# A change to a kernel

A Trainium2 kernel in raw Bass. Each change is traced through the code before it is run; then its result is given, and at the end why.

## The inputs

From the reference program:

~~~python
D_MODEL = 1024
BATCH = 1
SEQ = 256
DEPTH = 2
CTX_LEN = 256
GRID_W = 64
EPS = 1e-6
MLA_HEADS = 4
MLA_Q_RANK = 256
MLA_KV_RANK = 128
MLA_NOPE = 64
MLA_ROPE = 32
MLA_V = 64
ROPE_BASE = 10000.0
Q_BLOCK = 128
NA_HEADS = 4
NA_DIM = 64
NA_KR = 8
NA_KC = 16
ML_HEADS = 4
ML_QK = 64
ML_V = 128
ML_CHUNK = 128
N_EXPERTS = 16
D_EXPERT = 1024
EC_FACTOR = 2
MLA_W = MLA_HEADS * MLA_V
NA_W = NA_HEADS * NA_DIM
ML_W = ML_HEADS * ML_V
IN_SIZES = (MLA_Q_RANK, MLA_KV_RANK, MLA_ROPE,
            NA_W, NA_W, NA_W,
            ML_HEADS * ML_QK, ML_HEADS * ML_QK, ML_W, ML_W, 4 * ML_HEADS,
            3 * D_MODEL)
D_IN = sum(IN_SIZES)
kernel_name = 'hybrid_mla_natten_mlstm_ecmoe_diffusion'
_drawn_inputs = setup_inputs
def setup_inputs(seed: int = 0) -> dict:
    key = jax.random.key(seed)
    ks = iter(jax.random.split(key, 32))
    nrm = lambda shape, scale: jax.random.normal(next(ks), shape, jnp.float32) * scale
    L, D = DEPTH, D_MODEL
    f_bias = jnp.linspace(3.0, 6.0, ML_HEADS)
    gate_base = jnp.concatenate([jnp.zeros(ML_HEADS), f_bias, jnp.zeros(ML_HEADS), f_bias])
    return {
        'x': nrm((BATCH, SEQ, D), 1.0),
        'c': nrm((BATCH, D), 1.0),
        'ctx': nrm((BATCH, CTX_LEN, D), 1.0),
        'c_ctx': nrm((D,), 1.0),
        'w_mod': nrm((L, D, 6 * D), 0.5 * D ** -0.5),
        'b_mod': nrm((L, 6 * D), 0.02),
        'g_pre1': 1.0 + nrm((L, D), 0.02),
        'g_post1': 1.0 + nrm((L, D), 0.02),
        'g_pre2': 1.0 + nrm((L, D), 0.02),
        'g_post2': 1.0 + nrm((L, D), 0.02),
        'w_in': nrm((L, D, D_IN), D ** -0.5),
        'g_q': 1.0 + nrm((L, MLA_Q_RANK), 0.02),
        'g_kv': 1.0 + nrm((L, MLA_KV_RANK), 0.02),
        'w_uq': nrm((L, MLA_Q_RANK, MLA_HEADS, MLA_NOPE + MLA_ROPE), MLA_Q_RANK ** -0.5),
        'w_ukv': nrm((L, MLA_KV_RANK, MLA_HEADS, MLA_NOPE + MLA_V), MLA_KV_RANK ** -0.5),
        'rpb': nrm((L, NA_HEADS, 2 * NA_KR - 1, 2 * NA_KC - 1), 0.1),
        'b_ml_gates': gate_base + nrm((L, 4 * ML_HEADS), 0.1),
        'g_ml': 1.0 + nrm((L, ML_W), 0.02),
        'w_br_mla': nrm((L, MLA_W, D), MLA_W ** -0.5),
        'w_br_na': nrm((L, NA_W, D), NA_W ** -0.5),
        'w_br_ml': nrm((L, ML_W, D), ML_W ** -0.5),
        'w_out': nrm((L, D, D), D ** -0.5),
        'w_router': nrm((L, D, N_EXPERTS), D ** -0.5),
        'w_e1': nrm((L, N_EXPERTS, D, D_EXPERT), D ** -0.5),
        'w_e3': nrm((L, N_EXPERTS, D, D_EXPERT), D ** -0.5),
        'w_e2': nrm((L, N_EXPERTS, D_EXPERT, D), D_EXPERT ** -0.5),
    }
def setup_inputs(seed=0):
    import zlib
    import numpy as np
    out = dict(_drawn_inputs(seed))
    spreads = {}
    factors = {'g_post2': 3.091, 'g_q': 7.716, 'g_kv': 2.715, 'rpb': 5.281}
    for name, (base, spread) in spreads.items():
        noise = np.random.default_rng([zlib.crc32(name.encode()), seed]).standard_normal(out[name].shape)
        drawn = base * np.exp(spread * noise) if base else spread * noise
        out[name] = jnp.asarray(drawn.astype(out[name].dtype))
    for name, factor in factors.items():
        out[name] = (out[name] * factor).astype(out[name].dtype)
    return out
~~~

## The kernel

This version passes the check below. Parts that the changes do not touch are left out, as marked.

~~~python
from contextlib import ExitStack
import numpy as np
import concourse.bass as bass
from concourse import mybir
F32 = mybir.dt.float32
ALU = mybir.AluOpType
ACT = mybir.ActivationFunctionType
AX = mybir.AxisListType
P = 128
D = 1024
KD = D // P
CTX = 256
# ... lines 13 to 209 left out
def backbone(nc, x, c, ctx, c_ctx, w_mod, b_mod, g_pre1, g_post1, g_pre2, g_post2, w_in, g_q, g_kv, w_uq, w_ukv,
             rpb, b_ml_gates, g_ml, w_br_mla, w_br_na, w_br_ml, w_out, w_router, w_e1, w_e3, w_e2, rope, out):
    with ExitStack() as stack:
# ... lines 213 to 215 left out
        def sem(name):
            if name not in sems:
                sems[name] = stack.enter_context(nc.semaphore(name))
            return sems[name]
# ... lines 220 to 242 left out
        vrow = sb("vrow", P)
        vcol = sb("vcol", 32)
# ... lines 245 to 348 left out
        ps = stack.enter_context(nc.psum_tensor("ps", [P, 8, 512], F32))
# ... lines 350 to 366 left out
        small = sem("small_loaded")
# ... lines 368 to 494 left out
            def own(ins):
                done[0] += 1
                ins.then_inc(sem("pool_own"), 1)
                pool.wait_ge(sem("pool_own"), done[0])
# ... lines 499 to 717 left out
                        ks = slice(4 * kh, 4 * kh + 4)
                        sc = modT[:, l, SC2 // 2, :, 2 * (SC2 % 2) + kh, s:s + 1]
                        sh = modT[:, l, SH2 // 2, :, 2 * (SH2 % 2) + kh, s:s + 1]
                        own(pool.tensor_tensor(wrs[:, s, ks, :], wrt[:, ks, :], sc.to_broadcast([P, 4, 2 * N_EXP]), ALU.mult))
                        own(pool.tensor_tensor(wsh[:, s, ks, :], wrt[:, ks, 0:N_EXP], sh.to_broadcast([P, 4, N_EXP]), ALU.mult))
                pool.nop().then_inc(sem("router_scaled"), 1)
            for l, L in enumerate(layers):
                if l:
                    gate_sums_made(l)
                router_weights(l)
                for g in range(GROUPS):
                    pool.wait_ge(sem("hot_ready"), before("hot_ready", l) + 2 * L.ns * (g + 1))
                    if g:
                        pool.wait_ge(sem("gt_tr"), before("gt_tr", l) + g)
                    for si in range(L.ns):
                        for c2 in range(2):
                            g_ = aff[:, c2 * L.ns + si, GROUP * g:GROUP * (g + 1)].rearrange("p (e j) -> p e j", j=1)
                            own(pool.tensor_tensor(Sgs[l][:, si, c2, :].rearrange("p (e j) -> p e j", e=GROUP),
                                                   hots[l][:, si, c2, :].rearrange("p (e j) -> p e j", e=GROUP),
                                                   g_.to_broadcast([P, GROUP, CAP]), ALU.mult))
                    pool.nop().then_inc(sem("weighted"), 1)
                    if g == 0:
                        pool.wait_ge(used, expert_load(l, 3, 0, 3) + 1 if l else expert_load(l, 2, 0, 3) + 1)
                        pool.memset(Ya[:, 4 - L.nt:4, :], 0.0).then_inc(sem("ya_added"), 1)
                if l == 0:
                    consts_again()
                    params_again()
                    gates_weights(1)
                    rope_weights(1)
                    v_ones(1)
                    rel_bias(1)
        @block.tensor
        def _(pe):
            taken = [0]
            def next_slot():
                n = taken[0]
                taken[0] += 1
                pe.wait_ge(landed(n), 16 * USE[n])
                return w_slot(n)
            def transpose(o, i, n):
                return pe.transpose(o, i, ident[0:n, 0:n])
            def keep_busy(n, cols):
                for _ in range(n):
                    pe.matmul(ps[:, 1, 0:cols], ident[:, :], X[:, 3, 0:cols], start=True, stop=True)
            def keep_warm(n, b):
                for _ in range(n):
                    pe.matmul(ps[:, b, 256:512], ident[:, :], X[:, 3, 0:256], start=False, stop=True, skip_group_check=True)
            def keep_clock(n, b):
                for _ in range(n):
                    pe.matmul(ps[:, b, 0:P], ident[:, :], ident[:, :], start=True, stop=True)
            def first_mod(q, k):
                w = next_slot()[:, 0:D].rearrange("p (j n) -> p j n", j=4)
                for j in range(4):
                    mm = pe.matmul(ps[32 * j:32 * j + 32, 5 + q, 0:256], cT[:, k, :], w[:, j, :], start=k == 0, stop=k == KD - 1,
                                   skip_group_check=True)
                mm.then_inc(used, 1)
            def mods_done(l, u):
                mods = mods_summed(l, u - 2) + mods_summed(l, u - 1)
                if mods:
                    o, k = mods[-1]
                    pe.wait_ge(sem("mod_part"), KD * (o - 1) + k + 1)
                taken[0] += len(mods)
                return len(mods)
            def mod_sum(o, acc):
                pe.wait_ge(sem("mod_part"), KD * o)
                pe.wait_ge(sem("mod_row"), o)
                streams = mod_streams(o)
                for s in streams:
                    for j in range(4):
                        mm = pe.matmul(ps[32 * j:32 * j + 32, 6, :], pick[:, s, :], acc[s][:, 512 * j:512 * j + 512],
                                       start=s == streams[0], stop=s == 1, skip_group_check=True)
                mm.then_inc(sem("mod_summed"), 1)
            def merge_mods(l, u):
                if u == 7:
                    mod_turn(FIRST_GROUP[l])
                for o, first in SUMMED[l].items():
                    if u == first + KD:
                        mod_sum(o, mod_acc)
                    if u == first + KD + 2:
                        mod_turn(o)
# ... lines 798 to 803 stand in the diff
                    mm = transpose(ps[:, 7, 128 * i:128 * i + 128], mod_tmp[:, 128 * b:128 * b + 128], P)
                mm.then_inc(sem(FIRST_DONE[q] + "mod_tr"), 1)
            def mod_turn(o):
                l, g = MOD_GROUPS[o]
                src = mod_tmp[:, :] if g == 0 else gate_row(l, g)
                pe.wait_ge(sem("mod_row"), o + 1)
                if o:
                    pe.wait_ge(sem("mod_col"), o)
                for b in range(4):
                    cols = slice(128 * b, 128 * b + 128) if g == 0 else paired(b)
                    mm = transpose(ps[:, 7, 128 * b:128 * b + 128], src[:, cols], P)
                mm.then_inc(sem("mod_tr"), 1)
            def first_turn(t):
                pe.wait_ge(sem("n1_xn"), t + 1)
                for b in range(2):
                    if t >= 2:
                        pe.wait_ge(sem("raw_ctx"), 2 * (t - 2) + b + 1)
                    for i in range(4):
                        mm = transpose(ps[:, 2 * (t % 2) + b, P * i:P * i + P], xn1[:, t, (4 * b + i) * P:(4 * b + i + 1) * P], P)
                    mm.then_inc(sem("n1_tr"), 1)
            pj = [0]
            slot_done = [0]
            def first_mods(step):
                ks = FIRST_SUMMED[l][step]
                if ks:
                    pe.wait_ge(sem("mod_part"), KD * (FIRST_GROUP[l] - 1) + ks[-1] + 1)
                    taken[0] += len(ks)
                    slot_done[0] += len(ks)
            def project(l, name, o, pairs, release=False):
                i = pj_index(l, name)
                assert i == pj[0]
                pj[0] += 1
                if BANK_USED_BY[i] is not None:
                    pe.wait_ge(sem("proj_taken"), BANK_USED_BY[i] + 1)
                for k, (a, b) in enumerate(pairs):
                    mm = pe.matmul(o(ps[:, PROJECTION_BANK[i], :]), a, b, start=k == 0, stop=k == len(pairs) - 1)
                    if k == 0 and slot_done[0]:
                        mm.then_inc(used, slot_done[0])
                        slot_done[0] = 0
                mm.then_inc(sem("proj_ready"), 1)
                slot_done[0] += release
            def blk(w, n=BLK):
                return w[:, 0:KD * n].rearrange("p (k n) -> p k n", k=KD)
            def feature_major(l, name, w, j, tok, release):
                project(l, name, lambda b: b[:, tok],
                        [(w[:, k, j * P:(j + 1) * P], hT[:, k, tok]) for k in range(KD)], release)
            def token_major(l, name, w, t, release):
                project(l, name, lambda b: b[:, 0:BLK],
                        [(hT[:, k, t * P:(t + 1) * P], w[:, k, :]) for k in range(KD)], release)
            for l, L in enumerate(layers):
                tq = L.tq
                if l == 0:
# ... lines 856 to 863 stand in the diff
                        if k in (1, 3, 4, 5):
                            first_turn((1, 3, 4, 5).index(k))
                        elif k < 6:
                            keep_clock(2, 6)
                    first_mod_turn(0)
                    keep_clock(3, 6)
                else:
                    def h1_turn(t):
                        for k in range(KD):
                            mm = pe.matmul(ps[:, post_bank(t) + k // 4, k % 4 * P:(k % 4 + 1) * P], X[:, t, k * P:(k + 1) * P],
                                           diag[:, t, :], start=True, stop=True)
                            if k % 4 == 3:
                                mm.then_inc(sem("h1_tr"), 1)
                    for t in range(2):
                        pe.wait_ge(sem("diag_ready"), t + 1)
                        h1_turn(t)
                    w_mq, w_mk = blk(next_slot()), blk(next_slot())
                    for half in range(2):
                        if half == 0:
                            pe.wait_ge(sem("h1_dve"), 2)
                        else:
                            pe.wait_ge(sem("h1_dve"), 3)
                            pe.wait_ge(sem("h1_act"), 1)
                        for j in range(2):
                            for k in range(4 * half, 4 * half + 4):
                                pe.matmul(ps[:, PROJECTION_BANK[pj_index(1, f"mk{j}")], 0:CTX], w_mk[:, k, j * P:(j + 1) * P],
                                          hT[:, k, 0:CTX], start=k == 0, stop=k == KD - 1)
                    pe.wait_ge(sem("diag_ready"), 3)
                    h1_turn(2)
                    pe.wait_ge(sem("diag_ready"), 4)
                    h1_turn(3)
                    n = taken[0] + sum(len(ks) for ks in FIRST_SUMMED[1][0:2])
                    pe.wait_ge(landed(n), 16 * USE[n])
                    token_major(l, "mv00", blk(w_slot(n)), 0, False)
                    pe.wait_ge(sem("h1_act"), 3)
                    pe.wait_ge(sem("h1_dve"), 5)
                pe.wait_ge(sem("wgp_ready"), before("wgp_ready", l) + 1)
                def first_rows(k, names):
                    for name in names:
                        pe.wait_ge(sem(f"first_landed_{k // 4}"), 16)
                        j = (2 if name[:2] == "mk" else 0) + int(name[2])
                        mm = pe.matmul(ps[:, PROJECTION_BANK[pj_index(0, name)], :], first_w[k // 4][:, k % 4, j * P:(j + 1) * P],
                                       hT[:, k, :], start=k == 0, stop=k == KD - 1, skip_group_check=True)
                        if k == KD - 1:
                            assert pj[0] == pj_index(0, name)
                            pj[0] += 1
                            mm.then_inc(sem("proj_ready"), 1)
                def first_projections():
                    for k in range(KD):
                        pe.wait_ge(sem("n1_lat"), k + 1)
                        pe.wait_ge(sem("n1_ctx"), k + 1)
                        first_rows(k, ("mq0", "mq1"))
# ... lines 916 to 921 stand in the diff
                        if k == 4:
                            pe.wait_ge(sem("n1_lat"), KD)
                            pe.wait_ge(sem("n1_ctx"), KD)
                            parts_of("gate_parts", lambda k: mgw[:, k, :])
                        if k == 5:
                            gate_rows()
                def parts_of(name, stationary):
                    i = pj_index(l, name)
                    assert i == pj[0]
                    pj[0] += 1
                    if BANK_USED_BY[i] is not None:
                        pe.wait_ge(sem("proj_taken"), BANK_USED_BY[i] + 1)
                    for k in range(KD):
                        b = k % 4
                        mm = pe.matmul(ps[32 * b:32 * b + 32, PROJECTION_BANK[i], :], stationary(k), hT[:, k, :],
                                       start=k < 4, stop=k >= 4, skip_group_check=True)
                    mm.then_inc(sem("proj_ready"), 1)
                def gate_rows():
                    pe.wait_ge(sem("proj_taken"), pj_index(l, "gate_parts") + 1)
                    project(l, "gate_rows", lambda b: b[:, :], [(gate_sum.rearrange("p f d h -> p (f d h)"), gate_parts)])
                if l == 0:
                    first_projections()
                    first_mods(0)
                else:
                    parts_of("gate_parts", lambda k: mgw[:, k, :])
                    feature_major(l, "mq0", w_mq, 0, tq, False)
                    gate_rows()
                    feature_major(l, "mq1", w_mq, 1, tq, True)
                    for j in range(2):
                        feature_major(l, f"mk{j}", w_mk, j, slice(CTX, T), j == 1)
                first_mods(1)
                def rows_turn():
                    pe.wait_ge(sem("rows_ready"), before("rows_ready", l) + 1)
                    if l:
                        pe.wait_ge(sem("proj_taken"), pj_index(l, "mk0") + 1)
                    for r in range(2):
                        for t in range(4):
                            mm = transpose(ps[:, 4, 256 * r + 64 * t:256 * r + 64 * t + 64],
                                           R3[0:64, r, t * P:(t + 1) * P], 64)
                    mm.then_inc(sem("rows_tr"), 1)
                for half in range(2):
                    w = blk(next_slot())
                    for t in range(4):
                        if (l, half, t) != (1, 0, 0):
                            token_major(l, f"mv{half}{t}", w, t, t == 3)
                        if (l, half, t) == (1, 0, 1):
                            rows_turn()
                    if l == 0 and half == 0:
                        rows_turn()
                    first_mods(2 + half)
                pe.wait_ge(sem("cols_ready"), before("cols_ready", l) + 1)
                pe.wait_ge(sem("v_ones"), before("v_ones", l) + 1)
                pe.wait_ge(sem("proj_taken"), pj[0])
                def pair_scores_ml(h):
                    if h:
                        pe.wait_ge(sem("p_ready"), before("p_ready", l) + 2 * h)
                    for s in range(4):
                        for i in range(2):
                            mm = pe.matmul(ps[:, 2 * i + s // 2, 256 * (s % 2):256 * (s % 2) + 256],
                                           mk[64 * i:64 * i + 64, h // 2, s * P:(s + 1) * P], mq[64 * i:64 * i + 64, h // 2, tq],
                                           start=True, stop=True)
                            if s == 3:
                                mm.then_inc(sem("sc_ready"), 1)
                def scores_ml(h):
                    if l:
                        if h % 2 == 0:
                            pair_scores_ml(h)
                        return
                    if h:
                        pe.wait_ge(sem("p_ready"), before("p_ready", l) + 2 * h)
                    if h % 2 == 0:
                        for s in range(2):
                            for i in range(2):
                                pe.matmul(ps[:, 3 * i + s, :], mk[64 * i:64 * i + 64, h // 2, s * P:(s + 1) * P],
                                          mq[64 * i:64 * i + 64, h // 2, :], start=True, stop=True)
                    p0 = 64 * (h % 2)
                    for s in range(2, 4):
                        mm = pe.matmul(ps[:, 2, 256 * (s - 2):256 * (s - 2) + 256], mk[p0:p0 + 64, h // 2, s * P:(s + 1) * P],
                                       mq[p0:p0 + 64, h // 2, CTX:T], start=True, stop=True)
                    mm.then_inc(sem("sc_ready"), 1)
# ... lines 1002 to 1302 left out
                for j in range(L.nt):
                    turn_rows(j)
                    if l and j == 0:
                        pe.wait_ge(sem("shift_taken"), l + 1)
                        keep_clock(5, 7)
# ... lines 1308 to 1313 left out
                if l:
                    keep_clock(5, 7)
# ... lines 1316 to 1436 left out
                        if l and e >= N_EXP - 2 and q < 3:
                            keep_warm(2 if e == N_EXP - 2 else 1, y_bank)
                gather(0, gather_pieces(L, 0)[0:3])
                for e in range(N_EXP + 1):
                    if e < N_EXP:
                        expert_in(e, 0)
                    if e:
                        turn_units(e - 1)
                    g, at = divmod(e, GROUP)
                    if e == N_EXP - 2:
                        pe.wait_ge(sem("ya_added"), before("ya_added", l) + 1 + NB_ * (GROUPS - 1))
                        spread_gate2()
                    if at == 1 and g:
                        if l == 0 and g == 1:
                            pe.wait_ge(sem("mod_col"), 5)
                        scatter(g - 1)
                    pieces = gather_pieces(L, g + 1)
                    if at == 2 and g + 1 < GROUPS:
                        gather(g + 1, pieces[1:2])
                    if at == 3 and g + 1 < GROUPS:
                        turn_gates(g)
                        if l == 0 and g == 0:
                            mod_turn(4)
                    if e == N_EXP - 1:
                        pe.wait_ge(sem("gt_ready"), before("gt_ready", l) + GROUPS)
                        sums_into_banks((0,))
                    if e < N_EXP:
                        expert_in(e, 1)
                    if at == 2 and g + 1 < GROUPS and L.ns == 2:
                        gather(g + 1, pieces[2:3])
                    if e:
                        expert_out(e - 1)
                    if e == N_EXP - 2:
                        turn_gates(GROUPS - 1)
                        sums_into_banks((1, 2, 3))
                    if at == 1 and g + 1 < GROUPS:
                        gather(g + 1, pieces[0:1])
                    if at == 2 and g + 1 < GROUPS and L.ns == 2:
                        gather(g + 1, pieces[3:4])
                last_scatter()
        @block.scalar
        def _(act):
            done = [0]
            def own(ins):
                done[0] += 1
                ins.then_inc(sem("act_own"), 1)
                act.wait_ge(sem("act_own"), done[0])
            def copy(o, i):
                return act.activation(o, i, ACT.Copy)
            def rstd(o, i, n):
                own(act.activation(o, i, ACT.Ln, bias=eps_t[:, 0:1], scale=1.0 / n))
                return act.activation(o, o, ACT.Exp, scale=-0.5)
            def exp_ln():
                act.preload_act_table_set("natural_log_exp_and_others")
            def mod_cols(o):
                l, g = MOD_GROUPS[o]
                act.wait_ge(sem("mod_tr"), o + 1)
                src = ps[:, 7, :].rearrange("p (b j r) -> p b j r", b=4, r=32)[:, :, :, 0:2]
                copy(modT[:, l, g, :, :, :], src).then_inc(sem("mod_col"), 1)
            def norm_stat(which, t, junk):
                own(act.activation(junk, X[:, t, :], ACT.Square, accum_out=stat[:, t:t + 1]))
                rstd(stat[:, t:t + 1], stat[:, t:t + 1], D).then_inc(sem(f"n{which}_rstd"), 1)
            def h1_bank(t, b):
                act.wait_ge(sem("h1_tr"), 2 * t + b + 1)
                s_ = t // 2
                for i in range(4):
                    k = 4 * b + i
                    ins = act.activation(hT[:, k, t * P:(t + 1) * P], ps[:, post_bank(t) + b, i * P:(i + 1) * P], ACT.Identity,
                                         bias=mod_col(1, SH1, k, s_), scale=mod_col(1, SC1, k, s_))
                ins.then_inc(sem("h1_act"), 1)
            pj = [0]
            def bank(l, name):
                i = pj_index(l, name)
                assert i == pj[0]
                pj[0] += 1
                act.wait_ge(sem("proj_ready"), i + 1)
                return ps[:, PROJECTION_BANK[i], :]
            def took(ins):
                ins.then_inc(sem("proj_taken"), 1)
            def took_plain(o, i, func=ACT.Copy, scale=1.0):
# ... lines 1517 to 1530 stand in the diff
            exp_ln()
            for l, L in enumerate(layers):
                tq, nt = L.tq, L.nt
                if l == 0:
# ... lines 1535 to 1540 stand in the diff
                            copy(hT[:, 4 * b:4 * b + 4, t * P:(t + 1) * P],
# ... lines 1542 to 1547 stand in the diff
                            ins = copy(modT[:, 0, 0, b:4:2, q:4:2, :].rearrange("p h v r -> p v h r"), src)
                        ins.then_inc(sem(FIRST_DONE[q] + "mod_col"), 1)
                        act.wait_ge(sem(FIRST_DONE[q] + "mod_col"), 1)
                        for k in HALVES[q]:
                            v = hT[:, k, 0:CTX]
                            act.activation(v, v, ACT.Identity, bias=mod_col(0, SH1, k, 0), scale=mod_col(0, SC1, k, 0))\
                                .then_inc(sem("n1_ctx"), 1)
                else:
                    for t in range(2, 4):
                        h1_bank(t, 1)
                def value_taken(half, t):
                    took_plain(mv1[:, t, 2 * half:2 * half + 2, 0:ML_V],
                               bank(l, f"mv{half}{t}")[:, 0:256].rearrange("p (h v) -> p h v", h=2))
                if l:
                    value_taken(0, 0)
                took_plain(gate_parts, bank(l, "gate_parts"))
                if l:
                    took_plain(mq[:, 0, tq], bank(l, "mq0")[:, tq])
                act.wait_ge(sem("bml_loaded"), 128)
                b = bank(l, "gate_rows")
                for p0, row in ((0, rI), (64, rF)):
                    act.activation(row[p0:p0 + 32, :], b[p0:p0 + 32, :], ACT.Identity, bias=bml[p0:p0 + 32, l:l + 1])
                    ins = act.activation(row[p0 + 32:p0 + 64, :].rearrange("p (s t) -> p s t", s=2)[:, :, ::-1],
                                         b[p0 + 32:p0 + 64, :].rearrange("p (s t) -> p s t", s=2), ACT.Identity,
                                         bias=bml[p0 + 32:p0 + 64, l:l + 1])
                took(ins)
                act.wait_ge(sem("abs_f"), before("abs_f", l) + 1)
                own(act.activation(rA[64:128, :], rA[64:128, :], ACT.Exp, scale=-1.0))
                act.activation(rA[64:128, :], rA[64:128, :], ACT.Ln, bias=1.0).then_inc(sem("log1p"), 1)
                for c2 in range(l, 2):
                    took_plain(mq[:, c2, tq], bank(l, f"mq{c2}")[:, tq])
                for c2 in range(2):
                    took_plain(mk[:, c2, :], bank(l, f"mk{c2}"), scale=0.125)
                def rows_turned_taken():
                    act.wait_ge(sem("rows_tr"), before("rows_tr", l) + 1)
                    copy(gcol, ps[:, 4, 0:256].rearrange("p (t r) -> p t r", t=4))
                    act.activation(enm, ps[:, 4, 256:512].rearrange("p (t r) -> p t r", t=4), ACT.Exp, scale=-1.0)\
                        .then_inc(sem("cols_ready"), 1)
                for half in range(2):
                    for t in range(4):
                        if (l, half, t) != (1, 0, 0):
                            value_taken(half, t)
                        if (l, half, t) == (1, 0, 1):
                            rows_turned_taken()
                    if l == 0 and half == 0:
                        rows_turned_taken()
                for u in range(len(L.pairs)):
                    d = L.pairs[u][1]
                    for s in range(4):
                        act.wait_ge(sem("e1_ready"), before("e1_ready", l) + 4 * u + s + 1)
                        t0, t1, _ = span(L, d, s)
                        e = E[u % 2][:, s, t0 * P:t1 * P]
                        act.activation(e, e, ACT.Exp).then_inc(sem("exp_done"), 1)
                    if u < 2:
                        took_plain(turned_rows(nq[:, u, tq]), bank(l, f"nq{u}")[:, tq].rearrange("p (r c) -> p r c", c=GRID_W), scale=0.125)
                    elif u < 4:
                        took_plain(nk[:, u - 2, :], bank(l, f"nk{u - 2}"))
                    else:
                        took_plain(nv[:, u - 4, :], bank(l, f"nv{u - 4}")[:, 0:256])
                act.wait_ge(sem("num_used"), before("num_used", l) + len(L.pairs) * nt // 2)
                act.wait_ge(sem("act_own"), done[0])
                for t in L.chunks:
                    for h in range(HEADS):
                        ins = act.activation(E[0][:, t, 0:ML_V], hml[:, t, h, :], ACT.Square,
                                             accum_out=stat[:, 16 + 4 * t + h:17 + 4 * t + h])
                        own(ins)
                a = stat[:, 16 + 4 * L.chunks[0]:32]
                rstd(a, a, ML_V).then_inc(sem("head_rstd"), 1)
                b = bank(l, "ckv")
                copy(ckv, b)
                took(act.activation(sq[:, 2, :], b, ACT.Square))
                took_plain(kr_parts, bank(l, "kr_parts"))
                for c2 in range(2):
                    b = bank(l, f"cq{c2}")
                    copy(cq[:, c2, tq], b[:, tq])
                    took(act.activation(sq[:, c2, tq], b[:, tq], ACT.Square))
                b = bank(l, "kr")
                copy(kT[64:96, :, 0:CTX], b[64:96, 0:CTX].rearrange("p (a t) -> p a t", a=1).to_broadcast([32, HEADS, CTX]))
                copy(kr_a, b[64:96, CTX:T])
                took(copy(kr_b, b[96:128, 0:SEQ]))
# ... lines 1628 to 1640 left out
                for hp in range(HEADS // 2):
                    b = bank(l, f"k{hp}")
                    copy(kT[0:64, 2 * hp, :], b[0:64, :])
# ... lines 1644 to 1650 left out
                def pt_copy(i):
# ... lines 1652 to 1655 left out
                    copy(PT[i % 2][:, 0:n_], ps[:, 2 + i % 2, 0:n_]).then_inc(sem("attn_pt"), 1)
                half1, half2 = (slice(L.t0 + L_TOKENS[l] // 2 * i, L.t0 + L_TOKENS[l] // 2 * (i + 1)) for i in range(2))
                def part_copy(n, name, g0, g1):
# ... lines 1659 to 1664 left out
                    copy(dst, src).then_inc(sem("part_copied"), 1)
# ... lines 1666 to 1704 left out
                def gate2_taken(G):
                    for si, s in enumerate(L.streams):
                        for half in range(2):
                            act.wait_ge(sem("g2_ready"), before("g2_ready", l) + 2 * si + half + 1)
                            copy(G[:, s, 512 * half:512 * half + 512], ps[:, 4 + 2 * si + half, :]).then_inc(sem("g2_taken"), 1)
# ... lines 1710 to 1727 left out
                def rows_turned(j):
                    act.wait_ge(sem("xt_lo"), before("xt_lo", l) + j + 1)
                    copy(XTs[l][:, L.chunks[j], 0:4, :], ps[:, turned_bank(L, j), :].rearrange("p (k t) -> p k t", k=4))\
                        .then_inc(sem("xt_act"), 1)
                    if l == 0 and j == 0:
                        act.wait_ge(sem("xt_hi"), 1)
                        copy(XTs[0][:, 0, 4:KD, :], ps[:, turned_bank(L, 0) + 1, :].rearrange("p (k t) -> p k t", k=4))\
# ... lines 1735 to 1765 left out
                def gates_turned(g):
                    act.wait_ge(sem("gt_tr"), before("gt_tr", l) + g + 1)
                    copy(GT[:, 0:L.ns, :], ps[:, 4, 0:256 * L.ns].rearrange("p (s t) -> p s t", s=L.ns)).then_inc(sem("gt_ready"), 1)
# ... lines 1769 to 1771 left out
                for e in range(N_EXP + 1):
# ... lines 1773 to 1777 left out
                    if e:
                        act.wait_ge(sem("hid_tr"), before("hid_tr", l) + e)
                        copy(hidTs[l][:, 0:NW], ps[:, 2, 0:NW]).then_inc(sem("hidT_ready"), 1)
                    if e == N_EXP:
                        exp_ln()
                        for j in (1, 3):
# ... lines 1784 to 1788 left out
                            copy(Yg[3 * CAP:4 * CAP, si, at:at + NW], ps[j * CAP:(j + 1) * CAP, 1 if l else 3, 0:NW])\
# ... lines 1790 to 1839 left out
        def _(dve):
            done = [0]
            def own(ins):
                done[0] += 1
                ins.then_inc(sem("dve_own"), 1)
                dve.wait_ge(sem("dve_own"), done[0])
# ... lines 1846 to 1905 left out
            for l, L in enumerate(layers):
# ... lines 1907 to 2041 left out
                for c2 in range(2):
                    at = COL_GQ + 2 * l + c2
                    dve.scalar_tensor_tensor(out=cq[:, c2, tq], in0=cq[:, c2, tq], scalar=vcol[:, at:at + 1],
                                             in1=rs2[0][:, tq], op0=ALU.mult, op1=ALU.mult)
                dve.scalar_tensor_tensor(out=ckv, in0=ckv, scalar=vcol[:, COL_GKV + l:COL_GKV + l + 1],
                                         in1=rs2[1], op0=ALU.mult, op1=ALU.mult).then_inc(sem("lowrank_ready"), 1)
                for h in range(HEADS):
                    dve.wait_ge(sem("hm_tr"), before("hm_tr", l) + h + 1)
                    at = COL_GML + 4 * l + h
                    dve.tensor_scalar(mT[:, h, tq], ps[:, 4 + h % 2, tq], vcol[:, at:at + 1], None, ALU.mult)\
# ... lines 2052 to 2371 left out
_INS = ['x', 'c', 'ctx', 'c_ctx', 'w_mod', 'b_mod', 'g_pre1', 'g_post1', 'g_pre2', 'g_post2', 'w_in', 'g_q', 'g_kv',
        'w_uq', 'w_ukv', 'rpb', 'b_ml_gates', 'g_ml', 'w_br_mla', 'w_br_na', 'w_br_ml', 'w_out',
# ... lines 2374 to 2392 left out
~~~

## The check

Each version is built for the chip and then run in the instruction-level simulator with its race detector on. The run must end, and the outputs must be finite and agree with the reference within bounds. A version can fail by a data race, a semaphore race, a deadlock, NaN or inf, wrong values, a read of memory that it has not written, or a refusal by the build. The simulator fills memory that was never written with NaN and refuses most reads of bytes that still belong to an earlier tile.

## Change 1, to the kernel above

~~~diff
--- before.py
+++ after.py
@@ -798,6 +798,7 @@
             def first_mod_turn(q):
                 pe.wait_ge(sem(FIRST_DONE[q] + "mod_row"), 1)
                 if q:
+                    pe.wait_ge(sem("vcol_ready"), 2)
                     pe.wait_ge(sem("first_mod_col"), 1)
                 for i in range(2):
                     b = 2 * q + i
@@ -856,8 +857,8 @@
                     pe.wait_ge(sem("ident_ready"), 1)
                     keep_clock(4, 6)
                     pe.wait_ge(sem("vrow_ready"), 1)
-                    transpose(ps[:, 7, 0:30], vrow[0:30, :], 30).then_inc(sem("vrow_tr"), 1)
-                    keep_clock(8, 6)
+                    transpose(ps[:, 7, 0:16], vrow[0:16, :], 16).then_inc(sem("vrow_tr"), 1)
+                    keep_clock(6, 6)
                     pe.wait_ge(sem("vcol_ready"), 1)
                     for k in range(KD):
                         first_mod(0, k)
@@ -916,6 +917,9 @@
                         if k == 3:
                             first_mod_turn(1)
                         first_rows(k, ("mk0", "mk1"))
+                        if k == 0:
+                            pe.wait_ge(small, 16 * 5)
+                            transpose(ps[:, 7, 256:286], vrow[0:30, :], 30).then_inc(sem("vrow_tr"), 1)
                         if k < 3:
                             for b in ((0, 1), (2, 3, 4, 5), (6, 7))[k]:
                                 first_mod(1, b)
@@ -1517,14 +1521,11 @@
                 took(act.activation(o, i, func, scale=scale))
             act.dma_start(vrow[0:8, :], c.rearrange("a (k p) -> (a k) p", p=P)).then_inc(small, 16)
             act.dma_start(vrow[8:16, :], c_ctx.rearrange("(k p) -> k p", p=P)).then_inc(small, 16)
-            act.dma_start(vrow[16:20, :], g_q.rearrange("l (k p) -> (l k) p", p=P)).then_inc(small, 16)
-            act.dma_start(vrow[20:22, :], g_kv).then_inc(small, 16)
-            act.dma_start(vrow[22:30, :], g_ml.rearrange("l (k p) -> (l k) p", p=P)).then_inc(small, 16)
-            act.wait_ge(small, 16 * 5)
+            act.wait_ge(small, 16 * 2)
             act.activation(vrow[0:16, :], vrow[0:16, :], ACT.Silu).then_inc(sem("vrow_ready"), 1)
             act.wait_ge(sem("vrow_tr"), 1)
             act.wait_ge(sem("consts_ready"), 1)
-            own(copy(vcol[:, 0:30], ps[:, 7, 0:30]))
+            own(copy(vcol[:, 0:16], ps[:, 7, 0:16]))
             for s, at in ((1, 0), (0, 8)):
                 ins = copy(cT[:, :, s:s + 1], vcol[:, at:at + 8].rearrange("p (k a) -> p k a", a=1))
             ins.then_inc(sem("vcol_ready"), 1)
@@ -1535,6 +1536,9 @@
                     act.wait_ge(sem("x_loaded"), 32)
                     for t in range(4):
                         norm_stat(1, t, junk1)
+                    act.dma_start(vrow[16:20, :], g_q.rearrange("l (k p) -> (l k) p", p=P)).then_inc(small, 16)
+                    act.dma_start(vrow[20:22, :], g_kv).then_inc(small, 16)
+                    act.dma_start(vrow[22:30, :], g_ml.rearrange("l (k p) -> (l k) p", p=P)).then_inc(small, 16)
                     for t in range(2, 4):
                         for b in range(2):
                             act.wait_ge(sem("n1_tr"), 2 * t + b + 1)
@@ -1542,6 +1546,9 @@
                                  ps[:, 2 * (t % 2) + b, :].rearrange("p (k n) -> p k n", k=4)).then_inc(sem("raw_lat"), 1)
                     act.wait_ge(sem("raw_ctx"), 4)
                     for q in range(2):
+                        if q:
+                            act.wait_ge(sem("vrow_tr"), 2)
+                            copy(vcol[:, 16:30], ps[:, 7, 272:286]).then_inc(sem("vcol_ready"), 1)
                         act.wait_ge(sem(FIRST_DONE[q] + "mod_tr"), 1)
                         for b in range(2):
                             src = ps[:, 7, P * b:P * b + P].rearrange("p (v h r) -> p v h r", v=2, h=2)[:, :, :, 0:2]
~~~

### Trace

**1. The hunks, in order.**
- `first_mod_turn(q)`, PE: for q = 1, a new wait `vcol_ready` >= 2 before the transposes into bank 7, columns 0:256.
- PE prologue: the vrow transpose shrinks from 30 rows to 16 (bank 7, columns 0:16), and `keep_clock` on bank 6 drops from 8 to 6 matmuls.
- `first_projections`, k == 0, PE: wait `small` >= 80, transpose `vrow[0:30]` into bank 7 columns 256:286, second increment of `vrow_tr`.
- ACT prologue: three DMAs leave, the wait becomes `small` >= 32, and the vcol copy covers columns 0:16.
- ACT after `norm_stat`: the three DMAs come back, into vrow rows 16:30.
- ACT in the q loop, q = 1: wait `vrow_tr` >= 2, copy bank 7 columns 272:286 to `vcol[:, 16:30]`, increment `vcol_ready`.

**2. Count of `small`.** ACT issues two DMAs (+16 each) and waits for 32. The other three are issued after that wait in ACT's program, so they cannot supply any part of 32. A DMA semaphore shared by transfers in flight is safe only at its full total, by the Trainium skill's DMA page. Here 32 is the total of everything issued, and later 2·16 + 3·16 = 80 is the total again. PE waits for 80. The old code waited for 80 after five DMAs, so the constant matches. Other users of `small` in omitted lines are not visible.

**3. First transpose, contents.** Rows 0:8 and 8:16 come from c and c_ctx. Silu writes `vrow[0:16]` and increments `vrow_ready`; PE waits for it. The transpose reads 16 partitions with `ident[0:16, 0:16]` and writes bank 7 columns 0:16. ACT copies exactly 0:16 after `vrow_tr` >= 1. `cT` reads vcol columns 0:8 and 8:16 after `own`. No unwritten row or column is read. The other former contents, columns 16:30, have no reader in these prologue lines.

**4. Second transpose, contents.** g_q has 2·256/128 = 4 rows (16:20), g_kv has 2 rows (20:22), g_ml has 2·512/128 = 8 rows (22:30). All 30 rows are written when PE passes `small` >= 80. Rows 0:16 carry Silu results that PE was already ordered behind by `vrow_ready`. Output column 256 + r holds row r, so row 16 is column 272 and row 29 is column 285. The source 272:286 has 14 columns and `vcol[:, 16:30]` has 14. The mapping is right. The write ends at column 286, inside the 512 of a bank, and the output is fp32.

**5. Is bank 7 being read when PE writes 256:286?** `first_mod_turn(0)` filled bank 7 columns 0:256, and ACT for q = 0 copies them to modT. Disjoint columns do not help, since a bank and quadrant accessed by two engines collides. Before the new transpose PE passed, at k = 0, `n1_ctx` >= 1. That increment is on an activation which ACT starts only after `act.wait_ge(sem(FIRST_DONE[q] + "mod_col"), 1)`, attached to the last of the q = 0 copies from bank 7. ACT is strict FIFO, and the last copy's completion is what is awaited. So the q = 0 reads are over. The earlier read, the vcol 0:16 copy, was closed by `vcol_ready` >= 1.

**6. Does ACT's new read of bank 7 meet another PE write?** After the transpose PE runs `first_mod(1, b)`, which writes bank 5 + 1 = 6, and the rows of k = 1, 2, 3 for mq. Next is `first_mod_turn(1)` at k = 3, writing bank 7 columns 0:256. It now waits `vcol_ready` >= 2, whose second increment rides on the new copy itself. The first increment is on the cT copy, so 2 needs both. That hazard is ordered.

Could mq or mk accumulate in bank 7 and lose its bits to the new transpose? PROJECTION_BANK is not printed. However, `first_mod_turn(1)` already transposes into bank 7 at k = 3, in the middle of the sums of all four names, and a transpose there would have cleared those bits in the passing version too. Hence none of the four lies in bank 7. gate_parts starts at k = 4, after the turn.

**7. Cycle between PE and ACT?** ACT q = 0 needs `first_mod_tr`, which PE gives before `first_projections`. ACT then emits `n1_ctx` for each k of `HALVES[0]`. With PE at k = 0 it needs `n1_lat` and `n1_ctx` >= 1, the first ACT product and a DVE product; the latter follows the first mod columns. DVE's lines are omitted, but they neither change nor have a printed dependence on the new copy. PE then needs the three DMAs, issued by ACT after the four `norm_stat` calls and before the raw_lat copies, with no wait on PE's k = 0. PE increments `vrow_tr` to 2. ACT at q = 1 copies and increments `vcol_ready` to 2. PE at k = 3 first needs `n1_ctx` >= 4; the old code also put `first_mod_turn(1)` there, so the q = 0 half must supply four. Then it waits `vcol_ready` >= 2 and `first_mod_col`, both reachable, and gives the second `mod_tr`, which ACT waits for after its copy. No cycle appears.

**8. Late readers of vcol 16:30.** DVE reads `COL_GQ`, `COL_GKV` and `COL_GML` columns in the low-rank and head scaling steps. Is the new copy, which has no `own`, ordered before them? PE observes `vcol_ready` >= 2 before `first_mod_turn(1)`. Its `mod_tr` releases ACT's q = 1 columns and `n1_ctx`, then the later projections; the `hm_tr` and low-rank work all come from there. PE's later increments carry the order to DVE, and the copy is complete at that point. The exact DVE waits for cq are omitted, but its inputs are ACT copies of projections issued after this chain. Closed through `vcol_ready` 2 and the `proj_ready`/`proj_taken` chain.

**9. Remaining places.** The new DMAs touch vrow rows 16:30 while only the 16-row transpose could still be reading, and ACT has already passed `vrow_tr` >= 1. vcol 0:16 and 16:30 are disjoint. Waits on `vcol_ready` >= 1 and `vrow_tr` >= 1 cannot be met by the second increments, which come much later behind them. Two fewer `keep_clock` matmuls remove no wait and produce no data. Operands are legal: ACT reads PSUM and writes SBUF, and the DMAs touch only DRAM and SBUF.

**10. Weighing.** No fault was found. The riskiest access is ACT's read of bank 7 columns 272:286 beside PE's turn into the same bank; `pe.wait_ge(sem("vcol_ready"), 2)` closes it, and `n1_ctx` closes the write before it. Remaining doubt lies in omitted users of `small`, `vrow` and `vcol`. The forecast is that the version passes.

Verdict before the run: it passes the check (chance of passing: 90 in 100).

### Result

The version passed the check. It also gave the right result on a Trainium2 chip.

## Why change 1 passed

A near version failed with a data race:

~~~text
PsumBankConflict: PSUM bank conflict (core 0): PE WRITE(ps) and the earlier Activation READ(ps) both use PSUM bank 7, partitions 0-31, and nothing orders them: the earlier instruction is Activation instruction #32 and engine PE is only synchronized with Activation instructions through #31.
Prior Instruction I-8618 : ACT Activation wait:S[vrow_tr]>=2 out=[dt.float32@vcol_set+16:[[32, 128], [1, 14]]] in=[dt.float32@ps_set+3856:[[4096, 128], [1, 14]], 0, 1, 0] func=ActivationFunctionType.Copy 
[cut]
~~~

From that version to this one:

~~~diff
--- before.py
+++ after.py
@@ -799,4 +799,5 @@
                 pe.wait_ge(sem(FIRST_DONE[q] + "mod_row"), 1)
                 if q:
+                    pe.wait_ge(sem("vcol_ready"), 2)
                     pe.wait_ge(sem("first_mod_col"), 1)
                 for i in range(2):
@@ -1548,5 +1549,5 @@
                         if q:
                             act.wait_ge(sem("vrow_tr"), 2)
-                            copy(vcol[:, 16:30], ps[:, 7, 272:286])
+                            copy(vcol[:, 16:30], ps[:, 7, 272:286]).then_inc(sem("vcol_ready"), 1)
                         act.wait_ge(sem(FIRST_DONE[q] + "mod_tr"), 1)
                         for b in range(2):
~~~

The fragile place is bank 7 between the second vrow transpose and `first_mod_turn(1)`. ACT reads columns 272:286 with `copy(vcol[:, 16:30], ps[:, 7, 272:286])`, and PE then transposes into columns 0:256 of the same bank. Disjoint columns do not help: the Trainium skill's PSUM page counts collisions by bank and quadrant.

PE's `first_mod_col` wait and its `n1_ctx` waits cover only ACT work from q = 0. The new copy is the first ACT work of q = 1, so they do not cover it. `vcol_ready` goes to 1 on the cT copy and to 2 on this copy, and `pe.wait_ge(sem("vcol_ready"), 2)` stands before the turn.

The near version lacks exactly that increment and wait. Its message names the read at `ps_set+3856`, and 7·512 + 272 = 3856, so it is this copy. PE is known to be synchronized only through ACT instruction #31, and the copy is #32. The PE write is likely the first transpose of `first_mod_turn(1)`; the message does not give its line.

The other direction holds too: `n1_ctx` >= 1 at k = 0 follows ACT's wait on the q = 0 modT copies, so the new transpose does not meet those reads.

The trace in hindsight. The forecast was right. Step 6 decided it, pairing the copy's increment with the wait for 2; the near version's message confirms that hazard. One detail there is incomplete: after the new transpose it lists "the rows of k = 1, 2, 3 for mq", but mk0 and mk1 for k = 1 and 2 also run before the turn. Its bank 7 exclusion covers all four names, so nothing changes.

The recounts hold: 32 and 80 on `small`, rows 4 + 2 + 8 = 14, columns 272:286. Step 7 (`HALVES`, DVE's `n1_lat`) and step 8 (DVE's waits before reading vcol 16:30) rested partly on left-out lines. The clean simulator run settles both doubts for the checker, along with other users of `small`. The chip run shows only that the result there was right.

To carry over. When a change adds a read of a PSUM bank by one engine, find the next access to that bank by another engine and check that its waits count, directly or through other engines' waits, an increment on that read, on later compute work or on a later drain of the reading engine, even when the columns are disjoint. Waits on earlier instructions of the reading engine do not cover it.
